# A change to a kernel

A Trainium2 kernel in Tile for eight cores. Each change is traced through the code before it is run; then its result is given, and at the end why.

## The reference

~~~python
import jax, jax.numpy as jnp
from jax import lax
import numpy as np
D_MODEL = 1024
BATCH = 1
SEQ = 512
DEPTH = 2
CHUNK = 64
SC_WIDTH = D_MODEL // 2
SC_KERNEL = 3
GLA_HEADS = 4
GLA_DK = D_MODEL // 2 // GLA_HEADS
GLA_DV = D_MODEL // GLA_HEADS
GLA_RANK = 16
GLA_GATE_NORM = 16.0
CF_KERNEL = 31
MLP_HIDDEN = 4 * D_MODEL
EPS = 1e-6
GLA_KEY = GLA_HEADS * GLA_DK
GLA_VAL = GLA_HEADS * GLA_DV
AB_SPLIT = (SC_WIDTH, SC_WIDTH, SC_WIDTH, GLA_KEY, GLA_KEY, GLA_VAL, GLA_VAL, GLA_RANK)
AB_IN = sum(AB_SPLIT)
AB_MIX = SC_WIDTH + GLA_VAL
kernel_name = "hybrid_shortconv_gla_conformer_trunk"
def rms_norm(x, g):
    xf = x.astype(jnp.float32)
    y = xf * lax.rsqrt(jnp.mean(jnp.square(xf), axis=-1, keepdims=True) + EPS)
    return (y * g.astype(jnp.float32)).astype(x.dtype)
def layer_norm(x, g, b):
    xf = x.astype(jnp.float32)
    mu = jnp.mean(xf, axis=-1, keepdims=True)
    xc = xf - mu
    y = xc * lax.rsqrt(jnp.mean(jnp.square(xc), axis=-1, keepdims=True) + EPS)
    return (y * g.astype(jnp.float32) + b.astype(jnp.float32)).astype(x.dtype)
def causal_depthwise_conv(x, w):
    K, C = w.shape
    return lax.conv_general_dilated(
        x, w[:, None, :].astype(x.dtype), window_strides=(1,), padding=[(K - 1, 0)],
        dimension_numbers=('NWC', 'WIO', 'NWC'), feature_group_count=C)
def split_cols(z, sizes):
    idx, acc = [], 0
    for s in sizes[:-1]:
        acc += s
        idx.append(acc)
    return jnp.split(z, idx, axis=-1)
def gla_chunked(q, k, v, gk, g_out, norm_g):
    B, T, _ = q.shape
    N = T // CHUNK
    out_dtype = v.dtype
    def heads(t, d):
        return t.reshape(B, N, CHUNK, GLA_HEADS, d).transpose(1, 0, 3, 2, 4).astype(jnp.float32)
    qh = heads(q, GLA_DK) * (GLA_DK ** -0.5)
    kh = heads(k, GLA_DK)
    vh = heads(v, GLA_DV)
    gh = heads(jax.nn.log_sigmoid(gk.astype(jnp.float32)) / GLA_GATE_NORM, GLA_DK)
    causal = jnp.tril(jnp.ones((CHUNK, CHUNK), dtype=bool))[None, None, :, :, None]
    def body(S, inp):
        qc, kc, vc, gc = inp
        b = jnp.cumsum(gc, axis=2)
        b_last = b[:, :, -1, :]
        o_inter = jnp.einsum('bhik,bhkv->bhiv', qc * jnp.exp(b), S)
        diff = b[:, :, :, None, :] - b[:, :, None, :, :]
        decay = jnp.where(causal, jnp.exp(jnp.minimum(diff, 0.0)), 0.0)
        attn = jnp.einsum('bhik,bhijk,bhjk->bhij', qc, decay, kc)
        o = o_inter + jnp.einsum('bhij,bhjv->bhiv', attn, vc)
        S_new = S * jnp.exp(b_last)[..., None] + jnp.einsum(
            'bhjk,bhjv->bhkv', kc * jnp.exp(b_last[:, :, None, :] - b), vc)
        return S_new, o
    S0 = jnp.zeros((B, GLA_HEADS, GLA_DK, GLA_DV), jnp.float32)
    _, o = lax.scan(body, S0, (qh, kh, vh, gh))
    o = o.transpose(1, 0, 3, 2, 4).reshape(B, T, GLA_HEADS, GLA_DV)
    o = rms_norm(o, norm_g) * jax.nn.silu(g_out.astype(jnp.float32).reshape(B, T, GLA_HEADS, GLA_DV))
    return o.reshape(B, T, GLA_VAL).astype(out_dtype)
def shortconv_gla_mixer(h, w_in, w_gk2, b_gk2, w_sc, gla_norm_g, w_out):
    z = h @ w_in
    sc_x, sc_b, sc_c, q, k, v, g_out, gk_lr = split_cols(z, AB_SPLIT)
    y_a = sc_b * causal_depthwise_conv(sc_c * sc_x, w_sc)
    gk = gk_lr @ w_gk2 + b_gk2
    y_b = gla_chunked(q, k, v, gk, g_out, gla_norm_g)
    return jnp.concatenate([y_a, y_b], axis=-1) @ w_out
def conformer_conv(h, w_pw1, b_pw1, w_dw, b_dw, ln_g, ln_b, w_pw2, b_pw2):
    u = h @ w_pw1 + b_pw1
    u1, u2 = jnp.split(u, 2, axis=-1)
    u = u1 * jax.nn.sigmoid(u2)
    d = causal_depthwise_conv(u, w_dw) + b_dw
    d = jax.nn.silu(layer_norm(d, ln_g, ln_b))
    return d @ w_pw2 + b_pw2
def setup_float32(seed: int = 0) -> dict:
    key = jax.random.key(0)
    ks = iter(jax.random.split(key, 32))
    ne = (DEPTH + 1) // 2
    no = DEPTH // 2
    D = D_MODEL
    def nrm(shape, scale):
        return jax.random.normal(next(ks), shape, jnp.float32) * scale
    def gain(shape):
        return 1.0 + nrm(shape, 0.02)
    return {
        "x": nrm((BATCH, SEQ, D), 1.0),
        "norm_mix_pre": gain((DEPTH, D)),
        "norm_mix_post": gain((DEPTH, D)),
        "norm_mlp_pre": gain((DEPTH, D)),
        "norm_mlp_post": gain((DEPTH, D)),
        "ab_w_in": nrm((ne, D, AB_IN), D ** -0.5),
        "gla_w_gk2": nrm((ne, GLA_RANK, GLA_KEY), GLA_RANK ** -0.5),
        "gla_b_gk2": nrm((ne, GLA_KEY), 0.01),
        "sc_w_conv": nrm((ne, SC_KERNEL, SC_WIDTH), SC_KERNEL ** -0.5),
        "gla_norm_g": gain((ne, GLA_DV)),
        "ab_w_out": nrm((ne, AB_MIX, D), AB_MIX ** -0.5),
        "cf_w_pw1": nrm((no, D, 2 * D), D ** -0.5),
        "cf_b_pw1": nrm((no, 2 * D), 0.01),
        "cf_w_dw": nrm((no, CF_KERNEL, D), CF_KERNEL ** -0.5),
        "cf_b_dw": nrm((no, D), 0.01),
        "cf_ln_g": gain((no, D)),
        "cf_ln_b": nrm((no, D), 0.01),
        "cf_w_pw2": nrm((no, D, D), D ** -0.5),
        "cf_b_pw2": nrm((no, D), 0.01),
        "mlp_w1": nrm((DEPTH, D, MLP_HIDDEN), D ** -0.5),
        "mlp_w2": nrm((DEPTH, MLP_HIDDEN, D), MLP_HIDDEN ** -0.5),
    }
def reference_float32(x, norm_mix_pre, norm_mix_post, norm_mlp_pre, norm_mlp_post,
              ab_w_in, gla_w_gk2, gla_b_gk2, sc_w_conv, gla_norm_g, ab_w_out,
              cf_w_pw1, cf_b_pw1, cf_w_dw, cf_b_dw, cf_ln_g, cf_ln_b, cf_w_pw2, cf_b_pw2,
              mlp_w1, mlp_w2):
    for layer in range(DEPTH):
        i = layer // 2
        h = rms_norm(x, norm_mix_pre[layer])
        if layer % 2 == 0:
            y = shortconv_gla_mixer(h, ab_w_in[i], gla_w_gk2[i], gla_b_gk2[i],
                                    sc_w_conv[i], gla_norm_g[i], ab_w_out[i])
        else:
            y = conformer_conv(h, cf_w_pw1[i], cf_b_pw1[i], cf_w_dw[i], cf_b_dw[i],
                               cf_ln_g[i], cf_ln_b[i], cf_w_pw2[i], cf_b_pw2[i])
        x = x + rms_norm(y, norm_mix_post[layer])
        h = rms_norm(x, norm_mlp_pre[layer])
        y = jnp.square(jax.nn.relu(h @ mlp_w1[layer])) @ mlp_w2[layer]
        x = x + rms_norm(y, norm_mlp_post[layer])
    return x
_drawn_inputs = setup_float32
def setup_float32(seed=0):
    import zlib
    import numpy as np
    out = dict(_drawn_inputs(seed))
    spreads = {}
    factors = {'norm_mix_post': 2.914,
     'norm_mlp_pre': 3.347,
     'norm_mlp_post': 10.866,
     'gla_b_gk2': 8.0,
     'gla_norm_g': 5.177,
     'cf_b_pw1': 8.0,
     'cf_b_dw': 5.486,
     'cf_ln_g': 24.762,
     'cf_ln_b': 49.831,
     'cf_b_pw2': 35.471}
    for name, (base, spread) in spreads.items():
        noise = np.random.default_rng([zlib.crc32(name.encode()), seed]).standard_normal(out[name].shape)
        drawn = base * np.exp(spread * noise) if base else spread * noise
        out[name] = __import__('jax').numpy.asarray(drawn.astype(out[name].dtype))
    for name, factor in factors.items():
        out[name] = (out[name] * factor).astype(out[name].dtype)
    return out
def setup_inputs():
    return {k: jnp.asarray(v).astype(jnp.bfloat16) for k, v in setup_float32(0).items()}
def reference(**inputs):
    out = reference_float32(**{k: v.astype(jnp.float32) for k, v in inputs.items()})
    return jax.tree.map(lambda v: v.astype(jnp.bfloat16), out)
~~~

## The kernel

This version passes the check below. Parts that the changes do not touch are left out, as marked.

~~~python
import numpy as np
import concourse.tile as tile
import concourse.bass as bass
from concourse import mybir
from concourse.libnrt import PhysicalAddress, get_dma_mask_from_physical, logical_to_physical_core_id
BF = mybir.dt.bfloat16
F32 = mybir.dt.float32
A = mybir.ActivationFunctionType
Op = mybir.AluOpType
ALL = [list(range(8))]
EPS = 1e-6
def input_shard_spec():
    m = ("core_a", "core_b", "hbm")
    return {
        "mlp_w1": (None, None, m),
        "cf_w_dw": (None, None, m),
        "cf_b_dw": (None, m),
    }
def kernel(tc, ins, outs):
    nc = tc.nc
    class Pinned:
        def __init__(self, eng):
            self.eng = eng
        def __getattr__(self, nm):
            f = getattr(self.eng, nm)
            def call(*a, **k):
                return tc.keep_in_program_order(f(*a, **k))
            return call
    V, S, P, T = Pinned(nc.vector), Pinned(nc.scalar), Pinned(nc.gpsimd), Pinned(nc.tensor)
# ... lines 30 to 52 left out
    with contextlib.ExitStack() as st:
        sb = st.enter_context(tc.sbuf_pool(name="sb", bufs=1))
        pm = st.enter_context(tc.psum_pool(name="pm", bufs=4))
        px = st.enter_context(tc.psum_pool(name="px", bufs=2))
        py = st.enter_context(tc.psum_pool(name="py", bufs=1))
        alias = {"hf1": "hf0", "hf2": "hf0", "xrow": "sg", "oall": "w_p2", "ud0": "rdst2", "ud1": "rdst3", "ud2": "rsrc2", "ud3": "rsrc3", "xc": "of", "sig": "sg", "EqR": "rdst2", "RB2": "rdst3", "ksb": "rsrc2", "kd": "rsrc3", "E2": "Ek", "gsb": "odst0", "gcl": "D", "dgr":"odst1", "xt": "rsrc0", "onesf": "rdst0", "r2b": "junk", "us": "of"}
        def tl(name, shape, dt=BF):
            return sb.tile(shape, dt, name=alias.get(name, name))
        def mm_bank(name="mm"):
            return pm.tile([128, 512], F32, name="mm")
        L = nc.sync
        G = nc.gpsimd
        identf = tl("identf", [128, 128], F32)
        S.dma_start(out=identf[:], in_=ident_d[:])
        vrA = tl("vrA", [8, 128])
        S.dma_start(out=vrA[:], in_=ins["norm_mix_pre"][0:1, :].rearrange("l (c p) -> (l c) p", p=128))
# ... lines 69 to 75 left out
        def gate(t, src):
            if src is not None:
                P.tensor_copy(t, src)
        def wcols(name, off, n, mul, src=None):
            t = tl(name, [128, 8, n])
            gate(t[0:1, 0, 0:1], src)
            L.dma_start(out=t[:], in_=w_in[:, bass.ds(j * mul + off, n)].rearrange("(k p) c -> p k c", p=128))
            return t
# ... lines 84 to 104 left out
        G.dma_start(out=foldf[:], in_=fold_d[:])
        fold = tl("fold", [128, 32])
        for nm, r0 in (("norm_mix_pre", 0), ("norm_mix_post", 16), ("norm_mlp_pre", 32), ("norm_mlp_post", 48)):
            G.dma_start(out=vr[r0:r0 + 16, :], in_=ins[nm][:, :].rearrange("l (c p) -> (l c) p", p=128))
# ... lines 109 to 121 left out
        def load_w1(l, src=None):
            for k in range(0, 8, 4):
                gate(w1[l][0:1, k, 0:1], src)
                L.dma_start(out=w1[l][:, k:k + 4], in_=ins["mlp_w1"][l, k * 128:(k + 4) * 128].rearrange("(k p) c -> p k c", p=128))
        def load_w2(src, k):
            gate(w2[0][0:1, k, 0:1], src)
            L.dma_start(out=w2[0][:, k:k + 2], in_=ins["mlp_w2"][0, bass.ds(pid * 512 + k * 128, 256), :].rearrange("(k p) c -> p k c", p=128))
# ... lines 129 to 149 left out
        def load_p1(src, h):
            gate(w_p1[0:1, h, 0, 0:1], src)
            L.dma_start(out=w_p1[:, h], in_=ins["cf_w_pw1"][0, :, bass.ds(pid * 128 + h * 1024, 128)].rearrange("(k p) c -> p k c", p=128))
        def load_p2(src, k0, k1):
            for k in range(k0, k1, 2):
                gate(w_p2[0:1, k, 0:1], src)
                L.dma_start(out=w_p2[:, k:k + 2], in_=ins["cf_w_pw2"][0, k * 128:(k + 2) * 128].rearrange("(k p) c -> p k c", p=128))
# ... lines 157 to 180 left out
        def warm(n, rhs=None):
            d = mm_bank()
            for _ in range(n):
                T.matmul(d[:], lhsT=onesd[:], rhs=wz[:] if rhs is None else rhs, start=True, stop=True)
        V.tensor_copy(ident[:], identf[:])
        warm(3)
        vpa = px.tile([128, 16], BF, name="sm")
# ... lines 188 to 191 left out
        KK = tl("KK", [128, 4, 4, 64])
        V.memset(KK[:], 0.0)
        at = tl("at", [128, 2, 128])
        V.memset(at[:], 0.0)
        up = tl("up", [128, 30 + 512])
        V.memset(up[:, 0:30], 0.0)
        vec = tl("vec", [128, 128], F32)
        vecb = tl("vecb", [128, 32])
        def bc(col, n=8, w=64):
            return vec[:, col:col + n].unsqueeze(2).broadcast_to([128, n, w])
        def bca(w):
            return veca[:, 0:8].unsqueeze(2).broadcast_to([128, 8, w])
# ... lines 204 to 206 left out
        RB = tl("RB", [128, 258], F32)
# ... lines 208 to 211 left out
        hr = hT[:, :, 2:258]
        def proj(o, w, c0=0, n=128, rhs=None, ks=range(8)):
            for k in ks:
                T.matmul(o, lhsT=w[:, k, c0:c0 + n], rhs=(hr if rhs is None else rhs)[:, k], start=(k == 0), stop=(k == 7), skip_group_check=True)
            return o
        lr_ps = mm_bank()[:, 0:32].rearrange("p (q c) -> p q c", q=2)
        rb_ps = mm_bank()[:, 0:256]
        lrt = tl("lrt", [128, 2, 16])
        tps = []
        for q in range(2):
            S.activation(junk[:], xt[:, q], A.Square, accum_out=ssq[:, q:q + 1])
            tp = px.tile([128, 8, 128], BF, name="sm")
# ... lines 224 to 229 left out
        def evac(q, a, b):
            V.tensor_tensor(out=hT[:, a:b, 2 + q * 128:2 + (q + 1) * 128], in0=tps[q][:, a:b], in1=veca[:, a:b].unsqueeze(2).broadcast_to([128, b - a, 128]), op=Op.mult)
# ... lines 232 to 236 left out
        lrp = px.tile([16, 256], BF, name="sm")
        for q in range(2):
            for k in range(8):
                T.matmul(lr_ps[:, q], lhsT=hr[:, k, q * 128:(q + 1) * 128], rhs=w_lr[:, k], start=(k == 0), stop=(k == 7), skip_group_check=True)
            V.tensor_scalar(out=lrt[:, q], in0=lr_ps[:, q], scalar1=rs[:, q:q + 1], scalar2=None, op0=Op.mult)
            if q == 0:
# ... lines 243 to 246 left out
        V.tensor_tensor(out=dgr[:], in0=identf[:].unsqueeze(1).broadcast_to([128, 2, 128]), in1=rs[:, 0:2].unsqueeze(2).broadcast_to([128, 2, 128]), op=Op.mult)
        vpb = px.tile([128, 2], BF, name="sm")
        T.transpose(vpb[:, 0:1], vrB[:], ident[0:1, 0:1])
        V.tensor_copy(veca[:, 8:9], vpb[:, 0:1])
        gk_ps = mm_bank()[:, 0:256]
        T.matmul(gk_ps, lhsT=wgk2[:], rhs=lrT[:], start=True, stop=True)
        T.matmul(rb_ps, lhsT=onesf[:, 0:128], rhs=dgr[:].rearrange("p q c -> p (q c)"), start=True, stop=True)
        t1 = tl("t1", [128, 256], F32)
        xg = tl("xg", [128, 256], F32)
        S.activation(t1[:], gk_ps, A.Abs, bias=veca[:, 8:9])
        V.tensor_scalar(out=xg[:], in0=gk_ps, scalar1=veca[:, 8:9], scalar2=-160.0, op0=Op.add, op1=Op.max)
        S.activation(t1[:], t1[:], A.Exp, scale=-1.0)
        S.activation(t1[:], t1[:], A.Ln, bias=1.0)
        S.copy(RB[:, 2:258], rb_ps)
        S.activation(junk[0:2], xh[:], A.Square, accum_out=ssq[0:2, 2:3])
        P.tensor_tensor(out=RB2[:], in0=RB[:], in1=RB[:], op=Op.mult)
        k_ps = proj(mm_bank()[:, 0:256], w_k)
        v_ps = mm_bank()[:].rearrange("p (b c) -> p b c", b=2)
        for tb in range(2):
            for k in range(8):
                T.matmul(v_ps[:, tb], lhsT=hr[:, k, tb * 128:(tb + 1) * 128], rhs=w_v[:, k], start=(k == 0), stop=(k == 7), skip_group_check=True)
        vsb = tl("vsb", [128, 2, 256])
        V.scalar_tensor_tensor(out=xg[:], in0=xg[:], scalar=0.0, in1=t1[:], op0=Op.min, op1=Op.subtract)
        ksb = tl("ksb", [128, 256])
        V.tensor_tensor_scan(out=Gt[:, 1:257], data0=onesf[:], data1=xg[:], initial=0.0, op0=Op.mult, op1=Op.add)
        ge16 = tl("ge16", [128, 1], F32)
        V.tensor_scalar(out=ge16[:], in0=Gt[:, 256:257], scalar1=1.0 / 16, scalar2=None, op0=Op.mult)
        V.tensor_tensor(out=ksb[:], in0=k_ps, in1=RB[:, 2:258], op=Op.mult)
# ... lines 275 to 277 left out
        V.tensor_tensor(out=kdE[:], in0=ksb[:], in1=E2[:], op=Op.mult)
        S.activation(rs[0:2, 2:3], ssq[0:2, 2:3], A.Ln, scale=1.0 / 1024, bias=eps[0:2])
        S.activation(rs[0:2, 2:3], rs[0:2, 2:3], A.Exp, scale=-0.5)
        for tb in range(2):
            S.activation(vsb[:, tb], v_ps[:, tb], A.Copy, scale=rs[:, tb:tb + 1])
        q_ps = mm_bank()[:, 0:256]
        kdp = px.tile([128, 2, 128], BF, name="sm")
        for tb in range(2):
# ... lines 286 to 292 left out
        D = tl("D", [128, 256], F32)
        sm = tl("sm_", [128, 132], F32)
        V.tensor_tensor(out=D[:].rearrange("p (m i) -> p m i", i=16), in0=Gm, in1=ref.unsqueeze(2).broadcast_to([128, 16, 16]), op=Op.subtract)
        kdET = tl("kdET", [128, 2, 128])
        V.tensor_copy(kdET[:], kdp[:])
        s_ps = py.tile([128, 256], F32, name="acc1")
# ... lines 299 to 305 left out
        def c44(x):
            return x.unsqueeze(2).broadcast_to([128, 4, 4])
        def s4(o):
            return sm[:, o:o + 16].rearrange("p (c s) -> p c s", c=4)
        V.tensor_tensor(out=s4(0), in0=refc, in1=c44(gs), op=Op.subtract)
        V.tensor_tensor(out=s4(16), in0=c44(ge), in1=refc, op=Op.subtract)
        Sout = tl("Sout", [128, 256])
        V.tensor_copy(Sout[:], s_ps[:])
        V.tensor_copy(sm[:, 48:64], ref)
        V.tensor_tensor(out=sm[:, 128:132], in0=ge, in1=gs, op=Op.subtract)
        V.tensor_tensor(out=sm[:, 64:128].rearrange("p (c s r) -> p c s r", c=4, s=4), in0=refc.unsqueeze(3).broadcast_to([128, 4, 4, 4]), in1=refc.unsqueeze(2).broadcast_to([128, 4, 4, 4]), op=Op.subtract)
        V.tensor_scalar(out=sm[:, 64:128], in0=sm[:, 64:128], scalar1=0.0, scalar2=None, op0=Op.min)
        V.memset(sm[:, 32:48], 0.0)
        S.activation(sm[:], sm[:], A.Exp, scale=1.0 / 16)
        S.activation(Eq[:], D[:], A.Exp, scale=1.0 / 16)
        er, el, erX, ec = sm[:, 0:16], sm[:, 16:32], sm[:, 48:64], sm[:, 128:132]
        dfac = sm[:, 64:128].rearrange("p (c s r) -> p c s r", c=4, s=4)
        def sub(x):
            return x[:].rearrange("p (m i) -> p m i", i=16)
        def b16(x):
            return x.unsqueeze(2).broadcast_to([128, 16, 16])
        kk = tl("kk", [128, 256])
        V.tensor_tensor(out=kk[:], in0=ksb[:], in1=Ek[:], op=Op.mult)
        kd = tl("kd", [128, 256])
        V.tensor_tensor(out=sub(kd), in0=sub(kk), in1=b16(el), op=Op.mult)
        kk4 = kk[:].rearrange("p (c s i) -> p c s i", c=4, s=4)
        g_ps = [mm_bank()[:, 0:256], mm_bank()[:, 0:256]]
        gsb = tl("gsb", [128, 2, 256], F32)
        gcl = tl("gcl", [128, 256], F32)
        sgt = tl("sgt", [128, 2, 256], F32)
        def gate_half(b):
            V.tensor_tensor(out=gsb[:, b], in0=g_ps[b], in1=RB[:, 2:258], op=Op.mult)
            V.tensor_scalar(out=gcl[:], in0=gsb[:, b], scalar1=-40.0, scalar2=None, op0=Op.max)
            S.activation(sgt[:, b], gcl[:], A.Exp, scale=-1.0)
            S.activation(sgt[:, b], sgt[:, b], A.Ln, bias=1.0)
            S.activation(sgt[:, b], sgt[:, b], A.Exp, scale=-1.0)
        proj(g_ps[0], w_g, 0)
        vps = px.tile([128, 128], BF, name="sm")
        T.transpose(vps[:], vr[:], ident[:])
        S.copy(vec[:], vps[:])
        S.copy(vecb[:], vps[:, 96:128])
        gate_half(0)
        qq = tl("qq", [128, 256])
        EqR = tl("EqR", [128, 256], F32)
        V.tensor_tensor(out=EqR[:], in0=Eq[:], in1=RB[:, 2:258], op=Op.mult)
        V.scalar_tensor_tensor(out=qq[:], in0=q_ps, scalar=float(128 ** -0.5), in1=EqR[:], op0=Op.mult, op1=Op.mult)
        kdp = px.tile([128, 2, 128], BF, name="sm")
# ... lines 353 to 356 left out
        tph = px.tile([128, 8, 2], BF, name="sm")
# ... lines 358 to 360 left out
        V.scalar_tensor_tensor(out=hT[:, :, 0:2], in0=tph[:], scalar=flags[:, 0:1], in1=bca(2), op0=Op.mult, op1=Op.mult)
        qb = tl("qb", [128, 256])
        V.tensor_tensor(out=sub(qb), in0=sub(qq), in1=b16(er), op=Op.mult)
        dg3 = tl("dg3", [128, 3, 128])
        Srx = tl("Srx", [128, 8, 256])
        with tc.collective(replica_groups=ALL, shared_outs=[Srx[:]], sems=1) as cc:
            inc = cc.remote_dma_broadcast_einops(Srx[:], Sout[:], remote_sem=cc.sems[0], repeat="R p f -> S p R f")
            qx = tl("qx", [128, 256])
            for s in range(4):
                if s == 1:
                    w_sb = wcols("w_sb", 512, 128, 128, Sout[0:1, 0:1])
                    for c0, c1 in ((0, 1), (1, 3)):
                        gate(w_o[0:1, c0, 0:1], Sout[0:1, 0:1])
                        src = ins["ab_w_out"][0, bass.ds(j * 128, 128), :].rearrange("(k p) c -> p k c", p=128) if c0 == 0 else ins["ab_w_out"][0, bass.ds(j * 256 + 512, 256), :].rearrange("(k p) c -> p k c", p=128)
                        L.dma_start(out=w_o[:, c0:c1], in_=src)
                P.tensor_tensor(out=KK[:, s, :, 0:16 * (s + 1)].rearrange("p c (s i) -> p c s i", i=16), in0=kk4[:, :, 0:s + 1],
                                in1=dfac[:, :, s, 0:s + 1].unsqueeze(3).broadcast_to([128, 4, s + 1, 16]), op=Op.mult)
# ... lines 378 to 396 left out
        HV = (slice(0, 4), slice(4, 8))
        def bk(r, n=4):
            return r[:].unsqueeze(1).broadcast_to([128, n, 64])
        def prep(gcol):
            S.activation(sqx[:], xres[:], A.Square)
            S.mul(xb2[:], xres[:], 2.0)
            if gcol is not None:
                V.tensor_tensor(out=xg2[:], in0=xres[:], in1=bc(gcol), op=Op.mult)
        def prep_pe():
            ps = px.tile([128, 64], F32, name="sm")
            for k in range(8):
                T.matmul(ps[:], lhsT=onesd[:], rhs=sqx[:, k], start=(k == 0), stop=(k == 7))
            S.copy(sx2[:], ps[:])
        e4 = tl("e4", [128, 2, 64], F32)
        def norms(ys2, gpost, gpre, homog, early):
            ps1 = px.tile([128, 64], F32, name="sm")
            if homog:
                T.matmul(ps1[:], lhsT=identf[:], rhs=e4[:, 0], start=True, stop=False)
            for a, b, y in ys2:
                if b == 8:
# ... lines 417 to 421 left out
                if early:
                    (P if a < 6 else V).tensor_tensor(out=st2[:, a:b, 0], in0=xb2[:, a:b], in1=yg[:, a:b], op=Op.mult)
                    if a < 6:
                        S.activation(st2[:, a:b, 1], yg[:, a:b], A.Square)
                for k in range(a, b):
                    T.matmul(ps1[:], lhsT=onesd[:], rhs=sq[:, k], start=(k == 0 and not homog), stop=(k == 7))
            if homog:
                S.activation(lg[:], ps1[:], A.Ln)
            else:
                S.activation(lg[:], ps1[:], A.Ln, bias=eps[:])
            S.activation(r1[:], lg[:], A.Exp, scale=-0.5)
# ... lines 433 to 435 left out
        def stat_mm(ps2, a, b):
            for k in range(a, b):
                T.matmul(ps2[:], lhsT=onesd[:], rhs=st2[:, k], start=(k == 0), stop=(k == 7))
        def stat_sum(ps2):
            V.tensor_tensor(out=m1[:], in0=ps2[:, 0], in1=r1[:], op=Op.mult)
            V.tensor_tensor(out=m2[:], in0=ps2[:, 1], in1=r1q[:], op=Op.mult)
            V.tensor_tensor(out=m1[:], in0=m1[:], in1=sx2[:], op=Op.add)
            V.tensor_tensor(out=m1[:], in0=m1[:], in1=m2[:], op=Op.add)
        Sb = tl("Sb", [128, 3, 256])
        u02 = mm_bank()[:].rearrange("p (b c) -> p b c", b=2)
        u1 = mm_bank()[:, 0:256]
        T.matmul(u02[:, 0], lhsT=kdT[0:64, 0], rhs=vsb[0:64, 0], start=True, stop=True, skip_group_check=True)
        T.matmul(u1, lhsT=kdT[64:128, 0], rhs=vsb[64:128, 0], start=True, stop=True, skip_group_check=True)
        T.matmul(u02[:, 1], lhsT=kdT[0:64, 1], rhs=vsb[0:64, 1], start=True, stop=True, skip_group_check=True)
        at_ps = px.tile([128, 2, 64], F32, name="sm")
        for c in range(4):
            pb = (c % 2) * 64
            for s in range(4):
                T.matmul(at_ps[pb:pb + 64, c // 2, s * 16:(s + 1) * 16], lhsT=KK[:, s, c], rhs=qq[:, c * 64 + s * 16:c * 64 + (s + 1) * 16], start=True, stop=True)
        sx = proj(mm_bank()[:, 0:258], w_sx, rhs=hT)
        sxs = tl("sxs", [128, 258], F32)
        S.copy(Sb[:, 0], u02[:, 0])
        gate_half(1)
        for h in range(2):
# ... lines 460 to 462 left out
        V.tensor_scalar(out=Sin[:], in0=Srx[:, bass.ds(vj, 1), :].rearrange("p a f -> p (a f)"), scalar1=flags[:, 0:1], scalar2=None, op0=Op.mult)
        V.scalar_tensor_tensor(out=Sb[:, 1], in0=Sb[:, 0], scalar=ec[:, 1:2], in1=u1, op0=Op.mult, op1=Op.add)
        V.scalar_tensor_tensor(out=Sb[:, 2], in0=Sb[:, 1], scalar=ec[:, 2:3], in1=u02[:, 1], op0=Op.mult, op1=Op.add)
        sc_ps = mm_bank()[:, 0:258]
        proj(sc_ps, w_sc, rhs=hT, ks=range(6))
        o_ps = [py.tile([128, 256], F32, name=f"acc{b}") for b in range(2)]
        for b in range(2):
            for tb in range(2):
                T.matmul(o_ps[b][:, tb * 128:(tb + 1) * 128], lhsT=vsb[:, tb, b * 128:(b + 1) * 128], rhs=at[:, tb], start=(tb == 0), stop=False, skip_group_check=True)
                for c in (2 * tb, 2 * tb + 1):
                    if c:
                        T.matmul(o_ps[b][:, c * 64:(c + 1) * 64], lhsT=Sb[:, c - 1, b * 128:(b + 1) * 128], rhs=qb[:, c * 64:(c + 1) * 64], start=False, stop=False, skip_group_check=True)
        load_w1(0, Srx[0:1, 0, 0:1])
        load_w2(Srx[0:1, 0, 0:1], 0)
# ... lines 477 to 482 left out
        V.tensor_tensor(out=sxs[:], in0=sx, in1=RB2[:], op=Op.mult)
        for b in range(2):
            T.matmul(o_ps[b][:], lhsT=Sin[:, b * 128:(b + 1) * 128], rhs=qx[:], start=False, stop=True, skip_group_check=True)
        sc = proj(sc_ps, w_sc, rhs=hT, ks=range(6, 8))
        osq = tl("osq", [128, 2, 256])
# ... lines 488 to 493 left out
        V.tensor_tensor(out=cx[:], in0=sc, in1=sxs[:], op=Op.mult)
        sb_ps = mm_bank()[:, 0:256]
        proj(sb_ps, w_sb, ks=range(4))
        oms = px.tile([128, 256], F32, name="sm")
# ... lines 498 to 502 left out
        S.activation(orr[:], orr[:], A.Exp, scale=-0.5)
        ya = mm_bank()[:, 0:256]
        for i in range(3):
            T.matmul(ya, lhsT=dg3[:, i], rhs=cx[:, i:i + 256], start=(i == 0), stop=(i == 2))
        sbs = tl("sbs", [128, 256], F32)
        V.tensor_tensor(out=sbs[:], in0=sb_ps, in1=RB[:, 2:258], op=Op.mult)
        ys = tl("ys", [128, 3, 256])
        V.tensor_tensor(out=ys[:, 1], in0=of[:, 0], in1=orr[:], op=Op.mult)
        V.tensor_tensor(out=ys[:, 0], in0=ya, in1=sbs[:], op=Op.mult)
        V.tensor_tensor(out=ys[:, 2], in0=of[:, 1], in1=orr[:], op=Op.mult)
        nag = [0]
        def fused(ys2, gpost, gpre, gnext, nwarm, homog, loads, extra=lambda: None, early=None):
            n = nag[0]
            nag[0] += 1
            kp = ((0, 1), (1, 3), (3, 5), (5, 8)) if early else ((0, 1), (1, 3), (3, 8))
            hs = tl(f"hs{n}", [128, 8, 64])
            hfa = tl(f"hf{n}", [128, 8 * 8 * 64])
# ... lines 520 to 524 left out
            def stats():
                ps2 = px.tile([128, 2, 64], F32, name="sm")
                stat_mm(ps2, 0, 8)
                stat_sum(ps2)
            def update():
                V.tensor_tensor(out=tb_[:], in0=yg[:], in1=bk(r1, 8), op=Op.mult)
                V.tensor_tensor(out=xres[:], in0=xres[:], in1=tb_[:], op=Op.add)
            with tc.collective(replica_groups=ALL, shared_outs=outs_, sems=len(kp) + (1 if early else 0)) as cc:
                norms(ys2, gpost, gpre, homog, early)
                incs = []
# ... lines 535 to 542 left out
                if early:
                    stats()
                    S.activation(r2[:], m1[:], A.Ln, bias=eps[:])
                    S.activation(r2[:], r2[:], A.Exp, scale=-0.5)
                    inc = cc.remote_dma_broadcast_einops(r2b[:], r2[:], remote_sem=cc.sems[-1], repeat="R p t -> S p R t")
                    S.preload_act_table_set("sigmoid_and_others")
                    loads(r2[0:1, 0:1])
                    update()
                else:
                    V.tensor_tensor(out=st2[:, :, 0], in0=xb2[:], in1=yg[:], op=Op.mult)
                    S.activation(st2[:, :, 1], yg[:], A.Square)
                warm(nwarm, sq[:].rearrange("p k t -> p (k t)"))
                extra()
                if not early:
                    loads(hs[0:1, 7, 0:1])
                for i, (a, b, dst) in enumerate(hf):
                    cc.wait_inc(cc.sems[i], incs[i], acquire=[dst])
                    if early:
                        early(hf[i])
                if early:
                    cc.wait_inc(cc.sems[-1], inc, acquire=[r2b[:]])
            def after():
                if not early:
                    stats()
                    S.activation(e4[:], m1[:].unsqueeze(1).broadcast_to([128, 2, 64]), A.Square, scale=EPS ** 0.5, bias=eps15[:])
                    if gnext is not None:
                        update()
                if gnext is not None:
                    prep(gnext)
            return (r2b if early else hf), after
        PIECES = ((0, 4), (4, 6), (6, 7), (7, 8))
        def reduce_scatter(make, loads):
            accs = [py.tile([128, 4, 64], F32, name=f"acc{h}") for h in range(2)]
            src = [tl(f"rsrc{i}", [128, 8, b - a, 64]) for i, (a, b) in enumerate(PIECES)]
            dst = [tl(f"rdst{i}", [128, 8, b - a, 64]) for i, (a, b) in enumerate(PIECES)]
            with tc.collective(replica_groups=ALL, shared_outs=[d[:] for d in dst], sems=len(PIECES)) as cc:
                incs = []
                for i, (a, b) in enumerate(PIECES):
                    for cb in range(a, b):
                        if cb == 0:
                            pre = [mm_bank(), mm_bank()]
                            for hbs in (range(3), range(3, 4)):
                                for q in range(2):
                                    make(q, pre[q], hbs)
                        elif cb > 1:
                            ps = mm_bank()
                            make(cb, ps, range(4))
                        if cb < 2:
                            ps = pre[cb]
                        o, pv = src[i][:, :, cb - a], ps[:].rearrange("p (s t) -> p s t", s=8)
                        if cb % 2:
                            S.copy(o, pv)
                        else:
                            V.tensor_copy(o, pv)
                    incs.append(cc.remote_dma_broadcast_einops(dst[i][:], src[i][:], remote_sem=cc.sems[i], rearrange="R p S c t -> S p R c t"))
                loads(src[-1][0:1, 0, 0, 0:1])
                for i, (a, b) in enumerate(PIECES):
                    cc.wait_inc(cc.sems[i], incs[i], acquire=[dst[i][:]])
                    if i >= 2:
                        accs.append(pm.tile([128, 4, 64], F32, name="mm"))
                    for r in range(8):
                        T.matmul(accs[i][:, 0:b - a], lhsT=ident[:], rhs=dst[i][:, r], start=(r == 0), stop=(r == 7), skip_group_check=True)
            return [(a, b, accs[i][:, 0:b - a]) for i, (a, b) in enumerate(PIECES)]
        def hidden(l, hf, after, sent=None):
            u = sb.tile([128, 4, 512], BF, name="u")
            banks = [mm_bank() for _ in range(4)]
            for a, b, src in hf:
                if b == 8:
                    after()
                for hb in range(4):
                    for k in range(a, b):
                        T.matmul(banks[hb][:], lhsT=w1[l][:, k, hb * 128:(hb + 1) * 128], rhs=src[:, :, k - a, :], start=(k == 0), stop=(k == 7))
            for hb in range(4):
                ur = sb.tile([128, 512], F32, name="ur", bufs=2)
                for t in ((0, 512),) if hb < 3 else ((0, 256), (256, 512)):
                    t = slice(*t)
                    S.activation(ur[:, t], banks[hb][:, t], A.Relu)
                    V.tensor_tensor(out=u[:, hb, t], in0=ur[:, t], in1=ur[:, t], op=Op.mult)
                if sent is not None:
                    sent(hb, u[:, hb])
            return u
        def mlp(l, hf, after, loads):
            u = hidden(l, hf, after)
            def make(cb, ps, hbs):
                if cb == 2:
                    prep_pe()
                for hb in hbs:
                    T.matmul(ps[:], lhsT=w2[l][:, hb, cb * 128:(cb + 1) * 128], rhs=u[:, hb], start=(hb == 0), stop=(hb == 3))
            return reduce_scatter(make, loads)
        def mlp_rows(hf, after):
            ud = [tl(f"ud{i}", [128, 8, 64]) for i in range(4)]
            yps = [py.tile([128, 256], F32, name=f"acc{q}") for q in range(2)]
            with tc.collective(replica_groups=ALL, shared_outs=[x[:] for x in ud], sems=4) as cc:
                incs = []
                def sent(hb, uu):
                    incs.append(cc.remote_dma_broadcast_einops(ud[hb][:], uu.rearrange("p (s t) -> p s t", s=8), remote_sem=cc.sems[hb], rearrange="R p S t -> S p R t"))
                u = hidden(1, hf, after, sent)
                load_w2f(len(w2q), u[0:1, 3, 511:512])
                for hb in range(4):
                    cc.wait_inc(cc.sems[hb], incs[hb], acquire=[ud[hb][:]])
                    for q in range(2):
                        for r in range(8):
                            for ch in range(2):
                                T.matmul(yps[q][64 * ch:64 * ch + 64, :], lhsT=ud[hb][:, r], rhs=w2f[hb, r][:, 512 * ch + 256 * q:512 * ch + 256 * q + 256],
                                         start=(hb == 0 and r == 0), stop=(hb == 3 and r == 7), skip_group_check=True, tile_position=(0, 64 * ch))
            return yps
        xrp = px.tile([128, 8, 64], BF, name="sm")
        for k in range(8):
            T.transpose(xrp[:, k], xr[:, k * 128:(k + 1) * 128], ident[0:64, 0:64])
        accs = [py.tile([128, 4, 2, 32], F32, name=f"acc{h}") for h in range(2)]
        OP = ((0, 4), (4, 6), (6, 8))
        osrc = [tl(f"osrc{i}", [128, 8, b - a, 32]) for i, (a, b) in enumerate(OP)]
        odst = [tl(f"odst{i}", [128, 8, b - a, 32]) for i, (a, b) in enumerate(OP)]
        V.tensor_copy(xres[:], xrp[:])
        S.activation(sqx[:], xres[:], A.Square)
        with tc.collective(replica_groups=ALL, shared_outs=[d[:] for d in odst], sems=3) as cc:
            incs = []
            for i, (a, b) in enumerate(OP):
                for c0 in range(a, b, 2):
                    ps = mm_bank()
                    for c in range(2):
                        for w in (1, 0, 2):
                            T.matmul(ps[:, c * 256:(c + 1) * 256], lhsT=w_o[:, w, (c0 + c) * 128:(c0 + c + 1) * 128], rhs=ys[:, w], start=(w == 1), stop=(w == 2))
                    pv = ps[:].rearrange("p (c s t) -> p c s t", c=2, s=8)
                    ov = osrc[i][:, :, c0 - a:c0 - a + 2].rearrange("p s c t -> p c s t")
                    if c0 in (2, 6):
                        S.copy(ov, pv)
                    else:
                        V.tensor_copy(ov, pv)
                    if c0 == 0:
                        V.tensor_tensor(out=xg2[:], in0=xres[:], in1=bc(32), op=Op.mult)
                    if c0 == 2:
                        S.mul(xb2[:], xres[:], 2.0)
                incs.append(cc.remote_dma_broadcast_einops(odst[i][:], osrc[i][:], remote_sem=cc.sems[i], rearrange="R p S c t -> S p R c t"))
            prep_pe()
            warm(2)
            for i, (a, b) in enumerate(OP):
                cc.wait_inc(cc.sems[i], incs[i], acquire=[odst[i][:]])
                for h in range(2):
                    for r in range(4):
                        T.matmul(accs[a // 4][:, a % 4:a % 4 + b - a, h], lhsT=ident[:], rhs=odst[i][:, 4 * h + r], start=(r == 0), stop=(r == 3), skip_group_check=True)
                if i == 0:
                    warm(2)
        load_w2(odst[2][0:1, 0, 0, 0:1], 2)
        def loads(src):
            load_p1(src, 0)
            load_p1(src, 1)
            load_p2(src, 0, 8)
            load_w1(1, src)
        hf, after = fused([(a, b, accs[a // 4][:, a % 4:a % 4 + b - a].rearrange("p c h t -> p c (h t)")) for a, b in OP], 16, 32, 8, 8, False, loads)
        diag = tl("diag", [128, 31, 32])
        pairm = tl("pairm", [128, 128], F32)
        grow = tl("grow", [128, 512])
        bp2 = tl("bp2", [1, 1024])
        def after_diag():
            after()
            P.tensor_copy(fold[:], foldf[:])
            P.tensor_tensor(out=diag[:], in0=fold[:].unsqueeze(1).broadcast_to([128, 31, 32]), in1=vecb[:, 1:32].unsqueeze(2).broadcast_to([128, 31, 32]), op=Op.mult)
            P.dma_start(out=pairm[:], in_=pair_d[:])
            for ch in range(2):
                P.dma_start(out=grow[64 * ch:64 * ch + 64, :], in_=ins["norm_mlp_post"][1:2, ch * 512:(ch + 1) * 512].broadcast_to([64, 512]))
            P.dma_start(out=bp2[:], in_=ins["cf_b_pw2"][:, :])
        ysum = mlp(0, hf, after_diag, lambda src: load_w2f(1, src))
        ups = []
        def pw1(piece):
            a, b, src = piece
            if not a:
                ups.extend((mm_bank(), mm_bank()))
            for q in (1, 0):
                for k in range(a, b):
                    T.matmul(ups[q][:], lhsT=w_p1[:, q, k], rhs=src[:, :, k - a, :], start=(k == 0), stop=(k == 7))
        r2b, after = fused(ysum, 48, 8, 40, 4, True, lambda src: load_w2f(5, src), early=pw1)
        sig = tl("sig", [128, 2, 8, 32], F32)
        late = after
        def tv(ps, h):
            return ps[:].rearrange("p (r h t) -> p h r t", r=8, h=2)[:, h]
        cps = [[mm_bank()[:, 0:256] for _ in range(4)], [px.tile([128, 256], F32, name="sm") for _ in range(2)] + [py.tile([128, 256], F32, name=f"acc{h}") for h in range(2)]]
        cev = tl("cev", [128, 2, 4, 256])
        dsrc = tl("dsrc", [128, 8, 2, 32])
        ddst = tl("ddst", [128, 8, 64])
        with tc.collective(replica_groups=ALL, shared_outs=[ddst[:]], sems=1) as cc:
            us = tl("us", [128, 2, 8, 32], F32)
            for h in range(2):
                V.tensor_tensor(out=sig[:, h], in0=tv(ups[1], h), in1=r2b[:, :, 32 * h:32 * h + 32], op=Op.mult)
                S.activation(sig[:, h], sig[:, h], A.Sigmoid, bias=vec[:, 95:96])
            for h in range(2):
                V.tensor_tensor(out=us[:, h], in0=tv(ups[0], h), in1=r2b[:, :, 32 * h:32 * h + 32], op=Op.mult)
            for h in range(2):
                V.scalar_tensor_tensor(out=up[:, 30 + 256 * h:286 + 256 * h].rearrange("p (r t) -> p r t", t=32), in0=us[:, h], scalar=vec[:, 94:95], in1=sig[:, h], op0=Op.add, op1=Op.mult)
            S.preload_act_table_set("natural_log_exp_and_others")
            late()
            for h in range(2):
                for t in range(31):
                    for g in range(4):
                        c = t % 4
                        T.matmul(cps[h][g][32 * c:32 * c + 32, :], lhsT=diag[32 * g:32 * g + 32, t, :], rhs=up[32 * g:32 * g + 32, t + 256 * h:t + 256 * h + 256],
                                 start=(t < 4), stop=(t >= 27), skip_group_check=True, tile_position=(32 * g, 32 * c))
                for g in range(4):
                    (S.copy if g % 2 else V.tensor_copy)(cev[:, h, g], cps[h][g])
            dps = [mm_bank()[:, 0:256] for h in range(2)]
            for h in range(2):
                for g in range(4):
                    T.matmul(dps[h][32 * g:32 * g + 32, :], lhsT=fold[:], rhs=cev[:, h, g], start=True, stop=True, skip_group_check=True, tile_position=(0, 32 * g))
            V.tensor_scalar(out=dsrc[:, :, 0], in0=dps[0].rearrange("p (s t) -> p s t", s=8), scalar1=vec[:, 96:97], scalar2=None, op0=Op.add)
            S.activation(dsrc[:, :, 1], dps[1].rearrange("p (s t) -> p s t", s=8), A.Identity, bias=vec[:, 96:97])
            prep_pe()
            inc = cc.remote_dma_broadcast_einops(ddst[:], dsrc[:].rearrange("p s h t -> p s (h t)"), remote_sem=cc.sems[0], rearrange="R p S t -> S p R t")
            load_w2f(9, dsrc[0:1, 0, 0, 0:1])
            cc.wait_inc(cc.sems[0], inc, acquire=[ddst[:]])
        xo_ps = mm_bank()
        for cb in range(8):
            ch = cb // 4
            T.matmul(xo_ps[64 * ch:64 * ch + 64, (cb % 4) * 128:(cb % 4) * 128 + 128], lhsT=xres[:, cb], rhs=identf[:], start=True, stop=True, skip_group_check=True, tile_position=(0, 64 * ch))
        xrow = tl("xrow", [128, 512], F32)
        S.copy(xrow[:], xo_ps[:])
        warm(2)
        mu = px.tile([128, 64], F32, name="sm")
        for k in range(8):
            T.matmul(mu[:], lhsT=onesd[:], rhs=ddst[:, k], start=(k == 0), stop=(k == 7))
        vps_ = px.tile([128, 64], F32, name="sm")
        for h in range(2):
            S.activation(sq[:, HV[h]], ddst[:, HV[h]], A.Square)
            for k in range(4 * h, 4 * h + 4):
                T.matmul(vps_[:], lhsT=onesd[:], rhs=sq[:, k], start=(k == 0), stop=(k == 7))
        mu2 = tl("mu2", [128, 64], F32)
        mus = tl("mus", [128, 64], F32)
        V.tensor_copy(mus[:], mu[:])
        V.tensor_tensor(out=mu2[:], in0=mus[:], in1=mus[:], op=Op.mult)
        xc = tl("xc", [128, 8, 64], F32)
        V.tensor_tensor(out=xc[:, HV[0]], in0=ddst[:, HV[0]], in1=bk(mus), op=Op.subtract)
        V.tensor_tensor(out=mu2[:], in0=vps_[:], in1=mu2[:], op=Op.subtract)
        V.tensor_scalar(out=mu2[:], in0=mu2[:], scalar1=0.0, scalar2=None, op0=Op.max)
        V.tensor_tensor(out=xc[:, HV[1]], in0=ddst[:, HV[1]], in1=bk(mus), op=Op.subtract)
        rl = tl("rl", [128, 64], F32)
        S.activation(rl[:], mu2[:], A.Ln, bias=eps[:])
        S.activation(rl[:], rl[:], A.Exp, scale=-0.5)
        V.tensor_tensor(out=xc[:, HV[0]], in0=xc[:, HV[0]], in1=bc(64, 4), op=Op.mult)
        P.tensor_tensor(out=xc[:, HV[1]], in0=xc[:, HV[1]], in1=bc(68, 4), op=Op.mult)
        accs = [py.tile([128, 4, 64], F32, name=f"acc{h}") for h in range(2)]
        for c in range(8):
            T.matmul(accs[c // 4][:, c % 4], lhsT=bp2[:, c * 128:(c + 1) * 128], rhs=ones1[:], start=(c % 4 == 0), stop=False, skip_group_check=True)
        warm(10)
        sl = tl("sl", [128, 8, 64])
        for h in range(2):
            V.tensor_tensor(out=xc[:, HV[h]], in0=xc[:, HV[h]], in1=bk(rl), op=Op.mult)
            V.tensor_tensor(out=xc[:, HV[h]], in0=xc[:, HV[h]], in1=bc(72 + 4 * h, 4), op=Op.add)
            S.activation(sl[:, HV[h]], xc[:, HV[h]], A.Silu)
            for c in range(8):
                for k in range(4 * h, 4 * h + 4):
                    T.matmul(accs[c // 4][:, c % 4], lhsT=w_p2[:, k, c * 128:(c + 1) * 128], rhs=sl[:, k], start=False, stop=(k == 7), skip_group_check=True)
        S.preload_act_table_set("natural_log_exp_and_others")
        r1r = tl("r1r", [128, 1], F32)
        def rows():
            yt = mm_bank()
            rp = px.tile([128, 1], F32, name="sm")
            for ch in range(2):
                T.matmul(rp[64 * ch:64 * ch + 64], lhsT=r1[0:1, :], rhs=identf[0:1, 0:1], start=True, stop=True, skip_group_check=True, tile_position=(0, 64 * ch))
            for cb in range(8):
                ch = cb // 4
                T.matmul(yt[64 * ch:64 * ch + 64, (cb % 4) * 128:(cb % 4) * 128 + 128], lhsT=yg[:, cb], rhs=ident[:], start=True, stop=True, skip_group_check=True, tile_position=(0, 64 * ch))
            V.tensor_copy(r1r[:], rp[:])
            V.scalar_tensor_tensor(out=xrow[:], in0=yt[:], scalar=r1r[:], in1=xrow[:], op0=Op.mult, op1=Op.add)
        hf, after = fused([(4 * i, 4 * i + 4, x[:]) for i, x in enumerate(accs)], 24, 40, None, 8, False, lambda src: load_w2f(3, src), rows)
        yps = mlp_rows(hf, after)
        sqr = tl("sqr", [128, 512])
        ss = tl("ss", [128, 2], F32)
        rr = tl("rr", [128, 1], F32)
        ygr = tl("ygr", [128, 512], F32)
        sps = px.tile([128, 1], F32, name="sm")
        T.matmul(sps[:], lhsT=e4[0:1].rearrange("p a t -> p (a t)"), rhs=identf[0:1, 0:1], start=True, stop=False)
        for q in range(2):
            S.activation(sqr[:, q * 256:(q + 1) * 256], yps[q][:], A.Square, accum_out=ss[:, q:q + 1])
            V.tensor_tensor(out=ygr[:, q * 256:(q + 1) * 256], in0=yps[q][:], in1=grow[:, q * 256:(q + 1) * 256], op=Op.mult)
            T.matmul(sps[:], lhsT=pairm[:], rhs=ss[:, q:q + 1], start=False, stop=(q == 1))
        S.activation(rr[:], sps[:], A.Ln)
        S.activation(rr[:], rr[:], A.Exp, scale=-0.5)
        oall = tl("oall", [128, 2, 8, 256])
        P.memset(oall[:, :, 1:8], 0.0)
        with tc.collective(replica_groups=ALL, shared_outs=[oall[:]], sems=2) as cc:
            for h in range(2):
                V.scalar_tensor_tensor(out=oall[:, h, 0], in0=ygr[:, h * 256:(h + 1) * 256], scalar=rr[:], in1=xrow[:, h * 256:(h + 1) * 256], op0=Op.mult, op1=Op.add)
            for arm in tc.SwitchCoreId([mybir.EngineType.Pool], n=512):
                rank = arm.logical % 8
                cores = [PhysicalAddress.from_phys(logical_to_physical_core_id(arm.logical - rank + r, arm.node_id_4), node_id=arm.node_id_4) for r in range(8)]
                if rank == 0:
                    cc.wait_entry_barrier(synchronizes=[])
                masks = [get_dma_mask_from_physical(c.phys, cores[0].phys) for c in cores]
                for h in range(2):
                    if rank:
                        cc.remote_dma(oall[:, h, rank], oall[:, h, 0], remote_sem=cc.sems[h], pid=cores[0].pnc, routing_id=arm.pa.rid, dma_engine_mask=masks[rank])
                    else:
                        cc.wait_inc(cc.sems[h], sum(bin(m).count("1") for m in masks[1:]), acquire=[oall[:, h, 1:8]])
        for h in range(2):
            for ch in range(2):
                for q in range(2):
                    p0 = ch * 64 + q * 32
                    c0 = ch * 512 + h * 256
                    (L if q else nc.scalar).dma_start(out=out[0, q * 256:(q + 1) * 256, c0:c0 + 256].rearrange("(r t) c -> t r c", t=32), in_=oall[p0:p0 + 32, h])
~~~

## The check

Each version is built for the chip and then run in the instruction-level simulator with its race detector on. The run must end, and the outputs must be finite and agree with the reference within bounds. A version can fail by a data race, a semaphore race, a deadlock, NaN or inf, wrong values, a read of memory that it has not written, or a refusal by the build. The simulator fills memory that was never written with NaN and refuses most reads of bytes that still belong to an earlier tile. Tile gives a tile its slot at its first write; tiles of one tag take their slots in the order in which the code first writes them, while other ready work may be reordered; a deadlock over slots is found when the kernel is built. The race detector takes semaphore waits and drains, with what follows from them, as order. Queue order serves between TensorE's matmuls and transposes, except in the row-tile case below; on another engine it does not order a compute instruction's write after an earlier compute instruction's read, whatever the distance. It also counts as data races, when nothing orders them, two engines on one PSUM bank and 32-partition quadrant, reads included; two matmuls from different row tiles of one tiling mode into one bank and quadrant; and two Pool instructions in which different Q7 cores both read or both write the same 16 partitions, the cores being counted from each operand's start partition. A wait on an engine's compute instruction covers its earlier compute instructions. Most reads of SBUF or PSUM bytes last written under another tensor's name are refused, padding included.

## Change 1, to the kernel above

~~~diff
--- before.py
+++ after.py
@@ -716,8 +716,8 @@
         late = after
         def tv(ps, h):
             return ps[:].rearrange("p (r h t) -> p h r t", r=8, h=2)[:, h]
-        cps = [[mm_bank()[:, 0:256] for _ in range(4)], [px.tile([128, 256], F32, name="sm") for _ in range(2)] + [py.tile([128, 256], F32, name=f"acc{h}") for h in range(2)]]
-        cev = tl("cev", [128, 2, 4, 256])
+        cps = [mm_bank() for _ in range(4)]
+        cev = tl("cev", [128, 4, 512])
         dsrc = tl("dsrc", [128, 8, 2, 32])
         ddst = tl("ddst", [128, 8, 64])
         with tc.collective(replica_groups=ALL, shared_outs=[ddst[:]], sems=1) as cc:
@@ -731,18 +731,18 @@
                 V.scalar_tensor_tensor(out=up[:, 30 + 256 * h:286 + 256 * h].rearrange("p (r t) -> p r t", t=32), in0=us[:, h], scalar=vec[:, 94:95], in1=sig[:, h], op0=Op.add, op1=Op.mult)
             S.preload_act_table_set("natural_log_exp_and_others")
             late()
-            for h in range(2):
-                for t in range(31):
+            for t0, t1, c0, n in ((0, 12, 0, 256), (0, 12, 256, 256), (12, 31, 0, 512)):
+                for t in range(t0, t1):
                     for g in range(4):
                         c = t % 4
-                        T.matmul(cps[h][g][32 * c:32 * c + 32, :], lhsT=diag[32 * g:32 * g + 32, t, :], rhs=up[32 * g:32 * g + 32, t + 256 * h:t + 256 * h + 256],
-                                 start=(t < 4), stop=(t >= 27), skip_group_check=True, tile_position=(32 * g, 32 * c))
-                for g in range(4):
-                    (S.copy if g % 2 else V.tensor_copy)(cev[:, h, g], cps[h][g])
-            dps = [mm_bank()[:, 0:256] for h in range(2)]
+                        T.matmul(cps[g][32 * c:32 * c + 32, c0:c0 + n], lhsT=diag[32 * g:32 * g + 32, t, :], rhs=up[32 * g:32 * g + 32, t + c0:t + c0 + n],
+                                 start=(t < 4 and c0 == 0), stop=(t >= 27), skip_group_check=True, tile_position=(32 * g, 32 * c))
+            for g in range(4):
+                (S.copy if g % 2 else V.tensor_copy)(cev[:, g], cps[g][:])
+            dps = [py.tile([128, 256], F32, name=f"acc{h}")[:] for h in range(2)]
             for h in range(2):
                 for g in range(4):
-                    T.matmul(dps[h][32 * g:32 * g + 32, :], lhsT=fold[:], rhs=cev[:, h, g], start=True, stop=True, skip_group_check=True, tile_position=(0, 32 * g))
+                    T.matmul(dps[h][32 * g:32 * g + 32, :], lhsT=fold[:], rhs=cev[:, g, 256 * h:256 * h + 256], start=True, stop=True, skip_group_check=True, tile_position=(0, 32 * g))
             V.tensor_scalar(out=dsrc[:, :, 0], in0=dps[0].rearrange("p (s t) -> p s t", s=8), scalar1=vec[:, 96:97], scalar2=None, op0=Op.add)
             S.activation(dsrc[:, :, 1], dps[1].rearrange("p (s t) -> p s t", s=8), A.Identity, bias=vec[:, 96:97])
             prep_pe()
~~~

### Trace

1. The hunks in order.
   - `cps` changes from eight [128,256] views (four "mm" banks, two "sm", `acc0`, `acc1`) to four whole "mm" banks of [128,512] F32.
   - `cev` changes from [128,2,4,256] to [128,4,512] BF.
   - The tap loop changes from two halves of 31 taps to three passes, `((0, 12, 0, 256), (0, 12, 256, 256), (12, 31, 0, 512))`, with `start=(t < 4 and c0 == 0)`.
   - The copies into `cev` move after all the taps and take [128,512] each.
   - `dps` moves from two "mm" banks to `acc0` and `acc1` of `py`.
   - The fold matmul's `rhs` becomes `cev[:, g, 256 * h:256 * h + 256]`.
   - No semaphore or collective line changes.

2. Slots of tag "mm". The pool has `bufs=4`, and four `cps` tiles fill it. The previous holders are the two `ups` banks, made in `pw1`, plus older tiles. The last readers of `ups` are the `sig` products (`ups[1]`) and the `us` products (`ups[0]`). Both stand before the tap loop, and both feed `up`, which the taps read.
   Could a `cps` tile wait on something behind itself? `cps[0]`, `cps[1]`, `cps[2]` and `cps[3]` are first written in that order, by t=0 for g=0..3. Two may take slots that older tiles left; the other two need the `ups` releases, whose readers wait on `r2b`, the `pw1` matmuls and other work earlier in the code. `late()` here runs `prep(40)`, which the printed code shows as two ScalarE operations and one VectorE operation with no PSUM tile. No "mm" tile is written between `ups` and `cps`, and the next one is `xo_ps`, after the copies. No cycle forms.

3. Slots of `acc0` and `acc1`. `py` has `bufs=1`. The prior owners are `accs[0]` and `accs[1]` of `reduce_scatter` in `mlp(0, ...)`. They are handed out as `ysum` and consumed in `norms` of the second `fused`. Part of `norms` is left out, but its `yg` and `sq` results are used before `after` returns, and the earlier version already wrote `acc0` and `acc1` at this place, through `cps[1][2]` and `cps[1][3]`. The new first write is later still.
   The next owner is `accs = [py.tile([128, 4, 64], ...)]` for the `bp2` matmuls. It needs the two readers of `dps`: the `V.tensor_scalar` and the `S.activation` into `dsrc`. Both precede the send and depend on nothing later. The tile is 256 × 4 = 1024 bytes, padded to one bank, so the eight banks remain 4 + 2 + 2.

4. Accumulation bits in `cps[g]`, with g=0 and c=0 as the case. Pass 1:
   - t=0 writes partitions 0–31, columns 0–255, with `start` true. The Trainium skill's PSUM page states that such a matmul clears the bits of the whole 2 KiB bank over the written quadrants, so columns 256–511 are clear as well.
   - t=4 and t=8 have `start` false and add on columns 0–255.

   Pass 2: t=0 has c0=256, so `start` is false. Does it add onto the old `ups` data in columns 256–511? The bits there are clear and no write has set them since, so it overwrites and sets them. t=4 and t=8 then add.
   Pass 3: t=12 covers columns 0–511 with every bit set and adds to both halves. The last of c=0 is t=28, with `stop` true.
   For c=3: t=3 starts, then 7 and 11; t=3, 7, 11 again at c0=256; then 15, 19, 23, 27. For c=2 the last is t=30, for c=1 it is t=29. Each quadrant gets its own clearing start in pass 1, because t=0..3 give c=0..3.

5. Does a later `start` wipe a partial sum? The only true starts are t<4 with c0=0. Pass 3 has c0=0 too, but its t begins at 12. Clearing all precedes every write at c0=256, and the sequence depends on issue order. `T` is `Pinned`, whose calls go through `tc.keep_in_program_order`, and the skill's TensorE page states that matmuls start and complete in program order. The result holds.

6. Row tiles and banks. `tile_position=(32 * g, 32 * c)` makes row tile g write only `cps[g]`, a bank of its own. Within a bank the row tile is constant and the four values of c go to four different quadrants. Successive writes to one quadrant therefore come from the same row and column tile, and queue order serves. The wider output does not bring a second row tile into any bank.

7. Operand bounds. `up` is [128, 542].
   - Pass 1, t=0 reads 0–255; t=11 reads 11–266.
   - Pass 2, t=0 reads 256–511; t=11 reads 267–522.
   - Pass 3, t=12 reads 12–523; t=30 reads 30–541, the last column exactly.

   Columns 0–29 come from the `V.memset`, 30–285 and 286–541 from the two `scalar_tensor_tensor` writes, h=0 and h=1. All are written under the name `up` earlier in the code. The moving width of 512 is the permitted maximum, and 512 F32 is one bank. `diag[32 * g:32 * g + 32, t, :]` is unchanged. The taps of each half still run 0–30: twelve from its own pass and nineteen from the shared one.

8. Copies and `cev`. `cps[g][:]` is [128,512] and `cev[:, g]` is [128,512]. All 128 partitions are written, since c runs 0–3, and all 512 columns, by step 4. VectorE takes g=0 and 2, ScalarE g=1 and 3, so no two engines share a bank. Each copy depends on the last taps of its tile, and Tile supplies that wait.
   Could a copy of bank 0 overlap TensorE writes? All taps into bank 0 are its writers, t=30 included, so it starts after them; matmuls still finishing in banks 1–3 are elsewhere. Bytes of `cev` per partition: 2·4·256·2 = 4096 before and 4·512·2 = 4096 now.

9. The fold. `cev[:, g, 0:256]` holds outputs 0–255 for channel group g, and 256:512 holds the rest, because column x of `cps` read `up` from t + x. That equals the old `cev[:, h, g]`. The output is `dps[h][32 * g:32 * g + 32, :]` with `tile_position=(0, 32 * g)`: K is 128 from partition 0, the column tile matches the start partition, and every quadrant has its own `start=True`. `fold` is written in `after_diag`.
   Is `dps[h]` usable as an AP? `py.tile(...)[:]` gives one, so both the slice and `.rearrange("p (s t) -> p s t", s=8)` apply: 256 = 8 × 32, which matches `dsrc[:, :, h]`.

10. Evacuation and removed uses. VectorE reads `acc0`, ScalarE reads `acc1`: separate banks. Fold matmuls for h=1 write `acc1` while VectorE may read `acc0`, again separate. The "sm" slots that `cps[1]` held are no longer taken there; `prep_pe` and then `mu` and `vps_` take theirs as before, with fewer predecessors. No wait was attached to the removed copies except those that Tile derives, and `xo_ps` now waits for the `cev` copies, which already precede the fold.

11. Weighing. No fault was met. The riskiest new access is the unstarted write of columns 256–511 in pass 2. The pass-1 matmul with `start=(t < 4 and c0 == 0)` on the same bank and quadrant closes it, since the clear spans the whole bank and TensorE is pinned to program order. `o_ps` builds its second half in the same way, though the argument rests on the clearing rule. Unseen parts of `fused` and `norms` touch only the release of earlier tiles. The forecast is that the version will pass.

Verdict before the run: it passes the check (chance of passing: 94 in 100).

### Result

The version passed the check.

## Why change 1 passed

A near version gave wrong values:

~~~text
AssertionError: relative error 1.095304e-01 > 2e-2
assert 0.10953041537647301 < 0.02
~~~

From that version to this one:

~~~diff
--- before.py
+++ after.py
@@ -737,5 +737,5 @@
                         c = t % 4
                         T.matmul(cps[g][32 * c:32 * c + 32, c0:c0 + n], lhsT=diag[32 * g:32 * g + 32, t, :], rhs=up[32 * g:32 * g + 32, t + c0:t + c0 + n],
-                                 start=(t < 4), stop=(t >= 27), skip_group_check=True, tile_position=(32 * g, 32 * c))
+                                 start=(t < 4 and c0 == 0), stop=(t >= 27), skip_group_check=True, tile_position=(32 * g, 32 * c))
             for g in range(4):
                 (S.copy if g % 2 else V.tensor_copy)(cev[:, g], cps[g][:])
~~~

The easiest place to break is the second pass, where taps 0 to 3 write columns 256 to 511 of banks whose columns 0 to 255 already hold twelve taps. The line that keeps it right is `start=(t < 4 and c0 == 0)`. The deciding rule is from the Trainium skill's PSUM page: a starting matmul clears the written-bits of the whole 2 KiB bank on the quadrants it writes, and leaves the data outside its own output.

With the clause, each quadrant's bits are cleared once, by t = 0 to 3 of pass 1. Pass 2 then finds clear bits in columns 256 to 511 and overwrites the old data there, and pass 3 adds to all 512 columns.

The near version has `start=(t < 4)`. Its second pass starts again in the same bank and quadrants and so clears the bits of columns 0 to 255. The next write to those columns is tap 12 to 15 of pass 3, one per quadrant; it overwrites, and taps 0 to 11 of the first 256 outputs are lost. That fits the message, a finite relative error of 1.095304e-01 against 2e-2, though the message names no instruction. On the chip this is not run; the page measured the same clearing on trn2.

The trace in hindsight. The forecast was right. Step 4 decided it, with step 5 on later starts; both agree with the near version's wrong values. Recounted: passes of 12, 12 and 19 taps, 31 per half; the last column read of `up` is 30 + 511 = 541 of 542; `cev` is 4096 bytes both ways. Step 3 rested partly on the left-out lines of `norms`, and step 2 on left-out bank history; the pass settles that the build finds no slot cycle and the simulator no race.

To carry over. When several matmul groups that are open at once share one PSUM bank and quadrant by columns, check that only the first matmul issued there starts, since each start clears the written-bits of the whole bank on those quadrants.
